# A change to a kernel

A Trainium2 kernel in Tile. Each change is traced through the code before it is run; then its result is given, and at the end why.

## The inputs

From the reference program:

~~~python
D_MODEL = 1024
BATCH = 1
SEQ = 1024
DEPTH = 2
CTX_LEN = 256
GRID_W = 64
Q_BLOCK = 128
ROPE_THETA = 10000.0
NORM_EPS = 1e-6
N_MIXERS = 2
GQA_HEADS = 16
GQA_KV_HEADS = 4
GQA_GROUP = GQA_HEADS // GQA_KV_HEADS
GQA_HEAD_DIM = 64
GQA_WIDTH = GQA_HEADS * GQA_HEAD_DIM
GQA_KV_WIDTH = GQA_KV_HEADS * GQA_HEAD_DIM
GQA_IN_COLS = 2 * GQA_KV_WIDTH + 2 * GQA_WIDTH
GQA_CTX_COLS = 2 * GQA_KV_WIDTH
MLA_HEADS = 16
MLA_NOPE = 64
MLA_ROPE = 32
MLA_V = 64
MLA_Q_LORA = 384
MLA_KV_LORA = 256
MLA_WIDTH = MLA_HEADS * MLA_V
MLA_CTX_COLS = MLA_KV_LORA + MLA_ROPE
MLA_IN_COLS = MLA_CTX_COLS + MLA_Q_LORA + MLA_WIDTH
kernel_name = "hybrid_gqa_mla_diffusion_block"
_drawn_inputs = setup_inputs
def setup_inputs(seed: int = 0) -> dict:
    key = jax.random.key(seed)
    ks = jax.random.split(key, 24)
    D = D_MODEL
    return {
        "x": _normal(ks[0], (BATCH, SEQ, D), 1.0),
        "c": _normal(ks[1], (BATCH, D), 1.0),
        "ctx": _normal(ks[2], (BATCH, CTX_LEN, D), 1.0),
        "c_ctx": _normal(ks[3], (D,), 1.0),
        "l0_w_mod": _normal(ks[4], (D, 3 * D), 0.5 * D ** -0.5),
        "l0_b_mod": _normal(ks[5], (3 * D,), 0.01),
        "l0_norm": _gain(ks[6], D),
        "l0_w_in": _normal(ks[7], (D, GQA_IN_COLS), D ** -0.5),
        "l0_q_norm": _gain(ks[8], GQA_HEAD_DIM),
        "l0_k_norm": _gain(ks[9], GQA_HEAD_DIM),
        "l0_w_out": _normal(ks[10], (GQA_WIDTH, D), GQA_WIDTH ** -0.5),
        "l1_w_mod": _normal(ks[11], (D, 3 * D), 0.5 * D ** -0.5),
        "l1_b_mod": _normal(ks[12], (3 * D,), 0.01),
        "l1_norm": _gain(ks[13], D),
        "l1_w_in": _normal(ks[14], (D, MLA_IN_COLS), D ** -0.5),
        "l1_kv_a_norm": _gain(ks[15], MLA_KV_LORA),
        "l1_w_kv_b": _normal(ks[16], (MLA_KV_LORA, MLA_HEADS * (MLA_NOPE + MLA_V)), MLA_KV_LORA ** -0.5),
        "l1_q_a_norm": _gain(ks[17], MLA_Q_LORA),
        "l1_w_q_b": _normal(ks[18], (MLA_Q_LORA, MLA_HEADS * (MLA_NOPE + MLA_ROPE)), MLA_Q_LORA ** -0.5),
        "l1_q_norm": _gain(ks[19], MLA_NOPE + MLA_ROPE),
        "l1_k_nope_norm": _gain(ks[20], MLA_NOPE),
        "l1_k_rope_norm": _gain(ks[21], MLA_ROPE),
        "l1_w_out": _normal(ks[22], (MLA_WIDTH, D), MLA_WIDTH ** -0.5),
    }
def setup_inputs(seed=0):
    import zlib
    import numpy as np
    out = dict(_drawn_inputs(seed))
    spreads = {}
    factors = {'ctx': 8.0,
     'c_ctx': 3.369,
     'l0_b_mod': 8.0,
     'l0_norm': 8.0,
     'l0_q_norm': 8.0,
     'l0_k_norm': 8.0,
     'l1_b_mod': 8.0,
     'l1_norm': 8.0,
     'l1_kv_a_norm': 8.0,
     'l1_q_a_norm': 8.0,
     'l1_w_q_b': 4.025,
     'l1_q_norm': 8.0,
     'l1_k_nope_norm': 8.0,
     'l1_k_rope_norm': 21.726}
    for name, (base, spread) in spreads.items():
        noise = np.random.default_rng([zlib.crc32(name.encode()), seed]).standard_normal(out[name].shape)
        drawn = base * np.exp(spread * noise) if base else spread * noise
        out[name] = __import__('jax').numpy.asarray(drawn.astype(out[name].dtype))
    for name, factor in factors.items():
        out[name] = (out[name] * factor).astype(out[name].dtype)
    return out
~~~

## The kernel

This version passes the check below. Parts that the changes do not touch are left out, as marked.

~~~python
from contextlib import ExitStack
import numpy as np
import concourse.bass as bass
import concourse.tile as tile
from concourse import mybir
from concourse.masks import make_identity
from concourse._compat import with_exitstack
F32 = mybir.dt.float32
F32R = mybir.dt.float32r
BF16 = mybir.dt.bfloat16
AF = mybir.ActivationFunctionType
ALU = mybir.AluOpType
AX = mybir.AxisListType
PSUM = bass.MemoryType.PSUM
DRAM = bass.MemoryType.DRAM
P = 128
D = 1024
KT = D // P
NL = 1024
NC = 256
NT = NL + NC
TL = NL // P
TT = NT // P
EPS = 1e-6
HALF = 512
def raw(ap):
    return ap.bitcast(F32)
@with_exitstack
def hybrid_kernel(ctx: ExitStack, tc: tile.TileContext, ins: dict, out: bass.AP, dbg=None):
    nc = tc.nc
    pe, act, dve, pool, sp = nc.tensor, nc.scalar, nc.vector, nc.gpsimd, nc.sync
    x_in = ins["x"][0]
    ctx_in = ins["ctx"][0]
# ... lines 34 to 40 stand in the diff
    pool.memset(mhalf, -0.5)
    x1d = dram.tile([NT, D], F32, name="x1d")
    gated = [dram.tile([2, D], F32, name=f"gated{i}") for i in range(2)]
    q0h = dram.tile([8, P, NT], F32, name="q0h")
    q0l = dram.tile([8, P, NT], F32, name="q0l")
# ... lines 46 to 56 left out
    sgd = [dram.tile([8, P, NT], F32, name="sgd0"), dram.tile([8, P, NL], F32, name="sgd1")]
    od = [dram.tile([8, P, NT], F32, name="od0"), dram.tile([8, P, NL], F32, name="od1")]
# ... lines 59 to 61 left out
    def mm3(ps, lh, ll, rh, rl, ks, first=True, last=True):
        ks = list(ks)
# ... lines 64 to 67 left out
    def staged(items, *stages):
        items = list(items)
        held = {}
        for t in range(len(items) + len(stages) - 1):
            for j, stage in enumerate(stages):
                i = t - j
                if 0 <= i < len(items):
                    held[i] = stage(items[i], held.get(i))
    def rstd_of(small, ss, n, tag):
        w = ss.shape[-1]
        ms = small.tile([P, w], F32, name=tag + "_ms", tag=tag + "_ms")
        dve.tensor_scalar(ms, ss, 1.0 / n, EPS, op0=ALU.mult, op1=ALU.add)
        rs = small.tile([P, w], F32, name=tag + "_rs", tag=tag + "_rs")
        pool.tensor_tensor(rs, ms, mhalf[:, :w], op=ALU.pow)
        return rs
    def ring_pair(dtype=F32R):
# ... lines 84 to 90 stand in the diff
        src = w[:, c0:c0 + cols].rearrange("(k p) n -> p k n", p=P)
        wid = min(cols, 1024)
        step = max(1, 1024 // cols)
        for k in range(0, kt, step):
            for c in range(0, cols, wid):
                n = min(step, kt - k)
                r = rawp.tile([P, 1024], F32, name="wraw", tag="wraw")
# ... lines 98 to 105 stand in the diff
    colsT = const.tile([P, 2, 32], F32, name="colsT")
# ... lines 107 to 145 stand in the diff
                sp.dma_start(brow[r:r + 1, :], ins[f"l{l}_b_mod"][2 * D:].rearrange("(o n) -> o n", o=1))
            pg = ps_mod.tile([4, 1024], F32, name="pg", tag="pm")[:2, :]
            for n in range(2):
                ns = slice(n * 512, (n + 1) * 512)
                pe.matmul(pg[:, ns], lhsT=fold, rhs=row[:, ns], start=True, stop=True)
            dve.tensor_add(brow, pg, brow)
            sp.dma_start(gated[l], brow)
            return
        t = ps_tp.tile([P, 512], F32, name="tp", tag="tp")
        for k in range(KT):
            pe.matmul(t[:, 2 * k:2 * k + 2], lhsT=row[:, k * P:(k + 1) * P], rhs=fold, start=True, stop=True)
        tv = t[:, :16].rearrange("p (k j) -> p k j", j=2)
        bias = colsT[:, l, 8 * sec:8 * sec + 8].unsqueeze(2).broadcast_to([P, KT, 2])
        if sec == 0:
            dve.tensor_tensor(Bv[l], tv, bias, op=ALU.add)
        else:
            nw = colsT[:, l, 24:32].unsqueeze(2).broadcast_to([P, KT, 2])
# ... lines 163 to 182 stand in the diff
        for k2 in range(KT // 2):
            t = ps_tp.tile([P, 512], F32, name="tp", tag="tp")
            for kk in range(2):
                for j in range(2):
                    k = 2 * k2 + kk
                    pe.transpose(t[:, kk * 256 + j * P: kk * 256 + (j + 1) * P], xs[j][:, k * P:(k + 1) * P], ident)
            h = tmpp.tile([P, 512], F32, name="hmod", tag="w512")
            for kk in range(2):
                k = 2 * k2 + kk
                dve.tensor_scalar(h[:, kk * 256:(kk + 1) * 256], t[:, kk * 256:(kk + 1) * 256],
                                  A[l][:, k, cond:cond + 1], Bv[l][:, k, cond:cond + 1], op0=ALU.mult, op1=ALU.add)
# ... lines 194 to 200 stand in the diff
        return (lambda k: hh[:, k, cs]), (lambda k: hl[:, k, cs])
    def alloc_hT(stl, stc, l):
        lat = stl.enter_context(tc.tile_pool(name=f"hlat{l}", bufs=1, reuse_waits="tile"))
        cxt = stc.enter_context(tc.tile_pool(name=f"hctx{l}", bufs=1, reuse_waits="tile"))
        return ((lat.tile([P, KT, NL], F32R, name="hh"), lat.tile([P, KT, NL], F32R, name="hl")),
                (cxt.tile([P, KT, NC], F32R, name="hhc"), cxt.tile([P, KT, NC], F32R, name="hlc")))
    def gate_slice(l, c, m, s0, n, w, hT, ps_mm, wk):
        hh, hl = hT[0 if s0 < NL else 1]
        hs = slice(s0 % NL, s0 % NL + n)
        ms = slice(m * P, (m + 1) * P)
        ps = ps_mm.tile([P, 512], F32, name="mm", tag="mm")
        mm3(ps[:, :n], lambda k: w[0][:, k, ms], lambda k: w[1][:, k, ms],
            lambda k: hh[:, k, hs], lambda k: hl[:, k, hs], range(KT))
        th = wk.tile([P, 512], F32, name="gth", tag="w512")
        act.activation(th[:, :n], ps[:, :n], AF.Tanh, scale=0.5)
        dve.scalar_tensor_tensor(th[:, :n], th[:, :n], 1.0, ps[:, :n], op0=ALU.add, op1=ALU.mult)
        sp.dma_start(sgd[l][4 * c + m, :, s0:s0 + n], th[:, :n])
    class Attention:
        def __init__(self, l, units, ops):
            self.l, self.units, self.ops = l, units, ops
            self.state = {}
            self.maxq, self.mainq = [], []
            for u in units:
                ms = [("lat", i) for i in range(8)] if u["kind"] == "lat" else []
                ms += [("ctx", 0), ("ctx", 1)]
# ... lines 226 to 238 stand in the diff
            self.vp = st.enter_context(tc.tile_pool(name=f"vp{l}", bufs=self.ops["vbufs"], reuse_waits="tile"))
            self.pp = st.enter_context(tc.tile_pool(name=f"pp{l}", bufs=3, reuse_waits="tile"))
            self.op = st.enter_context(tc.tile_pool(name=f"op{l}", bufs=2, reuse_waits="tile"))
            self.rd = st.enter_context(tc.tile_pool(name=f"rd{l}", bufs=4, space=DRAM))
            self.ps_s = st.enter_context(tc.tile_pool(name=f"pss{l}", bufs=2, space=PSUM, reuse_waits="tile"))
            self.ps_o = st.enter_context(tc.tile_pool(name=f"pso{l}", bufs=2, space=PSUM, reuse_waits="tile"))
        def load_v(self, u):
            key = (u["vg"], len(u["kts"]))
            if key not in self.vcache:
                vs = {}
                for kt in u["kts"]:
                    a = self.vp.tile([P, self.ops["vw"]], F32R, name="vh", tag="vh")
                    b = self.vp.tile([P, self.ops["vw"]], F32R, name="vl", tag="vl")
                    sp.dma_start(raw(a), vdh[self.l][u["vg"], kt])
# ... lines 253 to 297 left out
            ps = self.ps_s.tile([P, 1024], F32, name="st", tag="st")
# ... lines 299 to 310 left out
        def do_av(self, u, kt, ph, pl):
# ... lines 312 to 316 left out
            vh, vl = s["v"][kt]
            for src, v, f, e in ((ph, vh, True, False), (ph, vl, False, False), (pl, vh, False, True)):
                for n in range(2):
                    c0 = u["vcol"][n]
                    pe.matmul(s["av"][n], lhsT=v[:, c0:c0 + P], rhs=src[:, n * 512:(n + 1) * 512],
# ... lines 322 to 384 stand in the diff
            cond = 0 if tt < TL else 1
            if cond not in gb:
                gb[cond] = gp.tile([P, D], F32, name="gb", tag="gb")
                sp.dma_start(gb[cond], gated[l][cond:cond + 1, :].broadcast_to([P, D]))
            xt = xp.tile([P, D], F32, name="xt", tag="xt")
            sp.dma_start(xt, resid(tt))
            oh = op.tile([P, KT, P], F32R, name="oh", tag="oh")
            ol = op.tile([P, KT, P], F32R, name="ol", tag="ol")
            for ks in (slice(0, KT - 1), slice(KT - 1, KT)):
                sp.dma_start(raw(ol[:, ks, :]), od[l][ks, :, cs].rearrange("k p n -> p k n"))
                act.copy(oh[:, ks, :], raw(ol[:, ks, :]))
                dve.tensor_sub(ol[:, ks, :], raw(ol[:, ks, :]), raw(oh[:, ks, :]))
            ys = [ps_y.tile([P, 512], F32, name="y", tag="mm") for _ in range(2)]
            return oh, ol, xt, ys
        def mult(t, ks, first, last):
            oh, ol, xt, ys = t
            for n, (wh, wl) in enumerate(ws):
                mm3(ys[n], lambda k: oh[:, k, :], lambda k: ol[:, k, :],
                    lambda k: wh[:, k, :], lambda k: wl[:, k, :], ks, first, last)
        def add(tt, t):
            oh, ol, xt, ys = t
            cond = 0 if tt < TL else 1
            for n in range(2):
# ... lines 408 to 416 stand in the diff
            mult(ready[tt], range(KT - 1, KT), False, True)
            sink(tt, add(tt, ready[tt]))
        for tt in range(together, nt):
            t = load(tt)
            mult(t, range(KT), True, True)
            sink(tt, add(tt, t))
    w_in0 = ins["l0_w_in"]
    st0 = ExitStack()
    stP = ExitStack()
    ps_mm = stP.enter_context(tc.tile_pool(name="psmm0", bufs=3, space=PSUM, reuse_waits="tile"))
    stT = ExitStack()
    ps_tp = stT.enter_context(tc.tile_pool(name="pstp0", bufs=3, space=PSUM, reuse_waits="tile"))
    ps_mod = stT.enter_context(tc.tile_pool(name="psmod0", bufs=1, space=PSUM, reuse_waits="tile"))
    right = dict(side="right", reuse_waits="tile")
# ... lines 431 to 437 stand in the diff
    xs_all = {}
    def load_pair(pair):
        xs_all[pair] = []
        for j in range(2):
            tt = 2 * pair + j
            xt = xp.tile([P, D], F32, name="xt", tag="xt")
            src = x_in[tt * P:(tt + 1) * P, :] if tt < TL else ctx_in[(tt - TL) * P:(tt - TL + 1) * P, :]
            sp.dma_start(xt, src)
# ... lines 446 to 483 stand in the diff
        sq = wk.tile([P, 512], F32, name="sq", tag="w512")
        act.activation(sq[:, :n], ps, AF.Square)
        ss = small.tile([P, 8], F32, name="hss", tag="hss")
        dve.reduce_sum(ss[:, :nh], sq[:, :n].rearrange("p (h d) -> p h d", d=64), axis=AX.X)
        rs = rstd_of(small, ss[:, :nh], 64, f"h{nh}")
        pv = ps.rearrange("p (h d) -> p h d", d=64)
        t1 = wk.tile([P, 512], F32, name="t1", tag="w512")
        t1v = t1[:, :n].rearrange("p (h d) -> p h d", d=64)
# ... lines 492 to 503 left out
        dve.tensor_tensor(t1v, t1v, rs.unsqueeze(2).broadcast_to([P, nh, 64]), op=ALU.mult)
        return t1
    def head_store(qn, nh, tt, dst_h, dst_l, pair0):
        tp = ps_tp.tile([P, 512], F32, name="tp", tag="tp")
        npair = nh // 2
        for j in range(npair):
            pe.transpose(tp[:, j * P:(j + 1) * P], qn[:, j * P:(j + 1) * P], ident)
        th = sg2.tile([P, 4, P], F32R, name="th", tag="th")
        tl = sg2.tile([P, 4, P], F32R, name="tl", tag="tl")
        split(th[:, :npair, :], tl[:, :npair, :], tp[:, :npair * P].rearrange("p (a n) -> p a n", n=P))
        cs = slice(tt * P, (tt + 1) * P)
        sp.dma_start(dst_h[pair0:pair0 + npair, :, cs].rearrange("a p n -> p a n"), raw(th[:, :npair, :]))
        sp.dma_start(dst_l[pair0:pair0 + npair, :, cs].rearrange("a p n -> p a n"), raw(tl[:, :npair, :]))
    def proj_tile(tt, w, cols):
        ps = ps_mm.tile([P, 512], F32, name="mm", tag="mm")
        lh, ll = h_cols(hT, tt)
        mm3(ps[:, :cols], lh, ll, lambda k: w[0][:, k, :], lambda k: w[1][:, k, :], range(KT))
        return ps
    vsth = tab.tile([P, 4, 3, 64], F32R, name="vsth")
# ... lines 523 to 529 stand in the diff
        ps = proj_tile(tt, wkv, 512)
        kn = head_norm(ps[:, :256], 4, tt, tabs["k"])
        split(vsth[:, :, 1, :], vstl[:, :, 1, :], ps[:, 256:512].rearrange("p (h d) -> p h d", d=64))
        sp.dma_start(vdh[0][:, tt].rearrange("g p n -> p g n"), raw(vsth).rearrange("p g a b -> p g (a b)"))
        sp.dma_start(vdl[0][:, tt].rearrange("g p n -> p g n"), raw(vstl).rearrange("p g a b -> p g (a b)"))
        if tt % 2 == 0 and tt + 2 < TT:
# ... lines 536 to 556 stand in the diff
        r = slice(64 * (g % 2), 64 * (g % 2) + 64)
        lat = u["kind"] == "lat"
        if at.kcache.get("g") != g:
            KA = kp.tile([P, NT], F32R, name="KA", tag="KA")
            KB = kp.tile([65, NT], F32R, name="KB", tag="KB")
            ks = slice(0 if lat else NL, NT)
# ... lines 563 to 585 left out
        return dict(KA=KA, KB=KB, QA=QA, QB=QB, mq=QA, mk=KA, crow=QB[64:65, :])
    def l0_scores(s, kt):
        ks = slice(kt * P, (kt + 1) * P)
# ... lines 589 to 597 left out
    for g in (3, 0, 1, 2):
        units.append(dict(kind="ctx", g=g, vg=g, vcol=(64, 0), kts=[8, 9]))
    def gate_path(l, c, w, hT, nt, ps_mm, wk):
        for m in range(4):
            for s0 in range(0, nt, 512):
# ... lines 603 to 626 stand in the diff
        gp = st.enter_context(tc.tile_pool(name="gp0", bufs=1, **right))
# ... lines 628 to 637 stand in the diff
                sp.dma_start(x1d[tt * P:(tt + 1) * P, :], xt)
            norm_rows(xt, small)
            xs_of.setdefault(tt // 2, []).append(xt)
            if tt % 2 == 0:
# ... lines 642 to 651 stand in the diff
        mm3(ps[:, :cols], lh, ll, lambda k: w[0][:, k, :], lambda k: w[1][:, k, :], range(KT))
        return ps
    def bcast(tab, name, n):
        t = tab.tile([P, n], F32, name="bc_" + name)
        sp.dma_start(t, ins[name].rearrange("(o d) -> o d", o=1).broadcast_to([P, n]))
# ... lines 657 to 664 left out
        tab = st.enter_context(tc.tile_pool(name="tab1a", bufs=1, **right))
        wk = st.enter_context(tc.tile_pool(name="wk1b", bufs=6, **right))
        sg2 = st.enter_context(tc.tile_pool(name="stg1a", bufs=2, **right))
        latp = st.enter_context(tc.tile_pool(name="latp1a", bufs=3, **right))
        small = st.enter_context(tc.tile_pool(name="sml1b", bufs=3, **right))
# ... lines 670 to 709 left out
            tp = ps_tp.tile([P, 512], F32, name="tp", tag="tp")
# ... lines 711 to 751 left out
                tp = ps_tp.tile([P, 512], F32, name="tp", tag="tp")
                for j in range(4):
                    pe.transpose(tp[:, j * P:(j + 1) * P], kn[:, j * P:(j + 1) * P], ident)
                th = sg2.tile([P, 4, P], F32R, name="th", tag="th")
# ... lines 756 to 778 left out
        return dict(KH=KH, KL=KL, QH=QH, QL=QL, mq=QH[0:96, :], mk=KH[0:96, :], crow=QH[96:97, :])
    def l1_scores(s, kt):
        ks = slice(kt * P, (kt + 1) * P)
# ... lines 782 to 785 left out
    for p_ in range(8):
        ps_ = {}
        for par in range(2):
            h = 2 * p_ + par
            units.append(dict(kind="lat", h=h, pair=p_, pairst=ps_, par=par, vg=h // 4,
                              vcol=(192 * (h % 4 // 2) + 64 * par,) * 2, kts=list(range(TT))))
# ... lines 792 to 800 stand in the diff
        latp = st.enter_context(tc.tile_pool(name="latp1b", bufs=3, **right))
        small = st.enter_context(tc.tile_pool(name="sml1c", bufs=3, **right))
        w_qa = bcast(tab, "l1_q_a_norm", 384)
        w_q = bcast(tab, "l1_q_norm", 96)
        cosB, sinB = rope_tables(tab)
# ... lines 806 to 827 left out
            tp = ps_tp.tile([P, 512], F32, name="tp", tag="tp")
# ... lines 829 to 836 left out
        def q_expand(item, _):
# ... lines 838 to 844 left out
            for q4 in range(2):
# ... lines 846 to 858 left out
                t2 = small.tile([P, 4, 2, 2, 8], F32, name="qt2", tag="qt2")
                p5 = pv[:, :, 64:96].rearrange("p h (a s d) -> p h a s d", a=2, s=2)
                sv = swq[:, tt, :].rearrange("p (a s d) -> p a s d", a=2, s=2)
                for s_ in range(2):
# ... lines 863 to 869 stand in the diff
            w, c, tt = item
            cs = slice(tt * P, (tt + 1) * P)
            for q4 in range(2):
                h0 = 8 * c + 4 * q4
                tp = ps_tp.tile([P, 512], F32, name="tp", tag="tp")
                for j in range(4):
                    pe.transpose(tp[:96, j * P:(j + 1) * P], held[q4][:, j * 96:(j + 1) * 96], ident)
                th = sg2.tile([P, 4, P], F32R, name="th", tag="th")
                tl = sg2.tile([P, 4, P], F32R, name="tl", tag="tl")
                split(th[:96], tl[:96], tp[:96, :].rearrange("p (a n) -> p a n", n=P))
                sp.dma_start(q1h[h0:h0 + 4, :, cs].rearrange("a p n -> p a n"), raw(th[:96]))
                sp.dma_start(q1l[h0:h0 + 4, :, cs].rearrange("a p n -> p a n"), raw(tl[:96]))
# ... lines 882 to 917 stand in the diff
def _rope(rot_dim):
    f = np.float32
    row = np.repeat(np.arange(NL // 64, dtype=f), 64)
    col = np.tile(np.arange(64, dtype=f), NL // 64)
# ... lines 922 to 943 left out
~~~

## The check

Each version is built for the chip and then run in the instruction-level simulator with its race detector on. The run must end, and the outputs must be finite and agree with the reference within bounds. A version can fail by a data race, a semaphore race, a deadlock, NaN or inf, wrong values, a read of memory that it has not written, or a refusal by the build. The simulator fills memory that was never written with NaN and refuses most reads of bytes that still belong to an earlier tile. Tile gives a tile its slot at its first write; tiles of one tag take their slots in the order in which the code first writes them, while other ready work may be reordered; a deadlock over slots is found when the kernel is built. The race detector takes semaphore waits and drains, with what follows from them, as order. Queue order serves between TensorE's matmuls and transposes, except in the row-tile case below; on another engine it does not order a compute instruction's write after an earlier compute instruction's read, whatever the distance. It also counts as data races, when nothing orders them, two engines on one PSUM bank and 32-partition quadrant, reads included; two matmuls from different row tiles of one tiling mode into one bank and quadrant; and two Pool instructions in which different Q7 cores both read or both write the same 16 partitions, the cores being counted from each operand's start partition. A wait on an engine's compute instruction covers its earlier compute instructions. Most reads of SBUF or PSUM bytes last written under another tensor's name are refused, padding included.

## Change 1, to the kernel above

~~~diff
--- before.py
+++ after.py
@@ -34,7 +34,8 @@
     const = ctx.enter_context(tc.tile_pool(name="const", bufs=1))
     dram = ctx.enter_context(tc.tile_pool(name="dram", bufs=1, space=DRAM))
     ring = ctx.enter_context(tc.tile_pool(name="ring", bufs=2))
-    rawp = ctx.enter_context(tc.tile_pool(name="raw", bufs=2))
+    rawp = ctx.enter_context(tc.tile_pool(name="raw", bufs=3))
+    sm_pool = ctx.enter_context(tc.tile_pool(name="sm", bufs=3))
     ident = const.tile([P, P], F32, name="ident")
     make_identity(nc, ident)
     mhalf = const.tile([P, 8], F32, name="mhalf")
@@ -84,7 +85,12 @@
         a = ring.tile([P, 4096], dtype, name="wa", tag="wa")
         b = ring.tile([P, 4096], dtype, name="wb", tag="wb")
         return a, b
-    def load_weight(w, kt, c0, cols):
+    lo_turn = [0]
+    def sub_any(lo, a, b, share):
+        lo_turn[0] += 1
+        eng = dve if share and lo_turn[0] % share == 0 else pool
+        eng.tensor_sub(lo, a, b)
+    def load_weight(w, kt, c0, cols, share=2):
         a, b = ring_pair()
         wh = a[:, : kt * cols].rearrange("p (k n) -> p k n", n=cols)
         wl = b[:, : kt * cols].rearrange("p (k n) -> p k n", n=cols)
@@ -98,8 +104,9 @@
                 rv = r[:, : n * wid].rearrange("p (k n) -> p k n", n=wid)
                 ks, cs = slice(k, k + n), slice(c, c + wid)
                 sp.dma_start(rv, src[:, ks, cs])
-                act.copy(wh[:, ks, cs], rv)
-                pool.tensor_sub(wl[:, ks, cs], rv, raw(wh[:, ks, cs]))
+                for j in range(n):
+                    act.copy(wh[:, k + j, cs], rv[:, j, :])
+                    sub_any(wl[:, k + j, cs], rv[:, j, :], raw(wh[:, k + j, cs]), share)
         return wh, wl
     s4 = const.tile([P, KT, 4], F32R, name="s4")
     fold = const.tile([4, 2], F32, name="fold")
@@ -107,39 +114,49 @@
     A = [const.tile([P, KT, 2], F32, name=f"A{i}") for i in range(2)]
     Bv = [const.tile([P, KT, 2], F32, name=f"B{i}") for i in range(2)]
     def cond_setup(sb, ps):
-        rows = sb.tile([P, 1024], F32, name="condrows", tag="xt")[:80, :P]
-        sp.dma_start(rows[64:72, :], ins["c"][0].rearrange("(a p) -> a p", p=P))
-        sp.dma_start(rows[72:80, :], ins["c_ctx"].rearrange("(a p) -> a p", p=P))
-        for l in range(2):
-            sp.dma_start(rows[32 * l:32 * l + 24, :], ins[f"l{l}_b_mod"].rearrange("(a p) -> a p", p=P))
-            sp.dma_start(rows[32 * l + 24:32 * l + 32, :], ins[f"l{l}_norm"].rearrange("(a p) -> a p", p=P))
+        rows = sb.tile([P, 1024], F32, name="condrows", tag="xt")[:16, :P]
+        sp.dma_start(rows[0:8, :], ins["c"][0].rearrange("(a p) -> a p", p=P))
+        sp.dma_start(rows[8:16, :], ins["c_ctx"].rearrange("(a p) -> a p", p=P))
         dve.tensor_add(fold, ident[0:4, 0:2], ident[0:4, 2:4])
-        t = ps.tile([P, 512], F32, name="tp", tag="tp")
-        pe.transpose(t[:, :80], rows, ident[:80, :80])
-        dve.tensor_copy(colsT, t[:, :64].rearrange("p (l j) -> p l j", l=2))
+        t = ps.tile([P, 512], F32, name="tp", tag="tp")[:, :16]
+        pe.transpose(t, rows, ident[:16, :16])
         th = const.tile([P, 16], F32, name="condth")
-        act.activation(th, t[:, 64:80], AF.Tanh, scale=0.5)
+        act.activation(th, t, AF.Tanh, scale=0.5)
         u = const.tile([P, 16], F32, name="condu")
-        dve.scalar_tensor_tensor(u, th, 1.0, t[:, 64:80], op0=ALU.add, op1=ALU.mult)
+        dve.scalar_tensor_tensor(u, th, 1.0, t, op0=ALU.add, op1=ALU.mult)
         dve.tensor_scalar(u, u, 0.5, None, op0=ALU.mult)
         uv = u.rearrange("p (j k) -> p k j", k=KT)
         dve.tensor_copy(s4[:, :, 0:2], uv)
         dve.tensor_sub(s4[:, :, 2:4], uv, raw(s4[:, :, 0:2]))
-    def mod_section(l, sec, tiles, sb, ps_mod, ps_tp, lo_eng):
+    def cols_setup(sb, ps):
+        rows = sb.tile([P, 1024], F32, name="colrows", tag="xt")[:64, :P]
+        for l in range(2):
+            sp.dma_start(rows[32 * l:32 * l + 24, :], ins[f"l{l}_b_mod"].rearrange("(a p) -> a p", p=P))
+            sp.dma_start(rows[32 * l + 24:32 * l + 32, :], ins[f"l{l}_norm"].rearrange("(a p) -> a p", p=P))
+        t = ps.tile([P, 512], F32, name="tp", tag="tp")[:, :64]
+        pe.transpose(t, rows, ident[:64, :64])
+        dve.tensor_copy(colsT, t.rearrange("p (l j) -> p l j", l=2))
+    def mod_section(l, sec, tiles, sb, ps_mod, ps_tp, share):
         pm = ps_mod.tile([4, 1024], F32, name="pm", tag="pm")
         w = ins[f"l{l}_w_mod"]
         for k in range(KT):
-            r, hi, lo = tiles(k)
-            sp.dma_start(r, w[k * P:(k + 1) * P, sec * D:(sec + 1) * D])
-            act.copy(hi, r)
-            lo_eng.tensor_sub(lo, r, raw(hi))
-            for src in (hi, lo):
-                for n in range(2):
-                    ns = slice(n * 512, (n + 1) * 512)
-                    pe.matmul(pm[:, ns], lhsT=s4[:, k, :], rhs=src[:, ns],
-                              start=(k == 0 and src is hi), stop=(k == KT - 1 and src is lo))
+            c0 = 0
+            while c0 < D:
+                r, hi, lo = tiles()
+                wid = r.shape[1]
+                sp.dma_start(r, w[k * P:(k + 1) * P, sec * D + c0:sec * D + c0 + wid])
+                act.copy(hi, r)
+                sub_any(lo, r, raw(hi), share)
+                for src in (hi, lo):
+                    for n in range(0, wid, 512):
+                        pe.matmul(pm[:, c0 + n:c0 + n + 512], lhsT=s4[:, k, :], rhs=src[:, n:n + 512],
+                                  start=(k == 0 and src is hi), stop=(k == KT - 1 and src is lo))
+                c0 += wid
+                yield
         row = sb.tile([P, 1024], F32, name="modrow", tag="xt")[:4, :]
-        act.copy(row, pm)
+        for n in range(2):
+            ns = slice(n * 512, (n + 1) * 512)
+            (act.copy if n else dve.tensor_copy)(row[:, ns], pm[:, ns])
         if sec == 2:
             brow = sb.tile([P, 1024], F32, name="modbrow", tag="xt")[:2, :]
             for r in range(2):
@@ -163,20 +180,20 @@
             s1 = const.tile([P, KT, 2], F32, name="mods1", tag="mods1")
             dve.tensor_tensor(s1, tv, bias, op=ALU.add)
             dve.scalar_tensor_tensor(A[l], s1, 1.0, nw, op0=ALU.add, op1=ALU.mult)
-    def mod_in_ring(l, sec, sb, ps_mod, ps_tp):
-        a, b = ring_pair()
-        def tiles(k):
-            r = rawp.tile([P, 1024], F32, name="wraw", tag="wraw")
-            ns = slice((k % 4) * 1024, (k % 4 + 1) * 1024)
-            return r, a[:, ns], b[:, ns]
-        mod_section(l, sec, tiles, sb, ps_mod, ps_tp, pool)
+    def mod_sections(which, *args):
+        for l, sec in which:
+            yield from mod_section(l, sec, *args)
+            yield
+    def drain(gen):
+        for _ in gen:
+            pass
     def norm_rows(xt, small):
         junk = small.tile([P, D], BF16, name="junk", tag="junk", bufs=1)
         ss = small.tile([P, 1], F32, name="xss", tag="xss")
         act.activation(junk, xt, AF.Square, accum_out=ss)
         rs = rstd_of(small, ss, D, "x")
         dve.tensor_scalar(xt, xt, rs, None, op0=ALU.mult)
-    def modulate(l, pair, xs, hT, ps_tp, tmpp):
+    def modulate(l, pair, xs, hT, ps_tp, tmpp, share=2):
         cond = 1 if pair == 4 else 0
         hh, hl = hT[cond]
         cs = slice(0, 256) if cond else slice(pair * 256, pair * 256 + 256)
@@ -194,7 +211,7 @@
             hv = h.rearrange("p (k n) -> p k n", k=2)
             hi = hh[:, 2 * k2:2 * k2 + 2, cs]
             act.copy(hi, hv)
-            pool.tensor_sub(hl[:, 2 * k2:2 * k2 + 2, cs], hv, raw(hi))
+            sub_any(hl[:, 2 * k2:2 * k2 + 2, cs], hv, raw(hi), share)
     def h_cols(hT, tt):
         hh, hl = hT[0 if tt < TL else 1]
         cs = slice((tt % TL) * P, (tt % TL + 1) * P)
@@ -226,13 +243,15 @@
                 self.maxq += [(u, m, i == 0, i == len(ms) - 1) for i, m in enumerate(ms)]
                 self.mainq += [(u, kt) for kt in u["kts"]]
             self.mi = 0
+            self.step = 0
+            self.deferred = []
             self.vcache = {}
             self.kcache = {}
+            self.sm = sm_pool
         def open_early(self, st):
             l = self.l
             self.kp = st.enter_context(tc.tile_pool(name=f"kp{l}", bufs=2, side="right", reuse_waits="tile"))
             self.qp = st.enter_context(tc.tile_pool(name=f"qp{l}", bufs=self.ops["qbufs"], side="right", reuse_waits="tile"))
-            self.sm = st.enter_context(tc.tile_pool(name=f"sm{l}", bufs=3, side="right", reuse_waits="tile"))
             self.ps_m = st.enter_context(tc.tile_pool(name=f"psm{l}", bufs=1, space=PSUM, side="right", reuse_waits="tile"))
         def open_late(self, st):
             l = self.l
@@ -322,63 +341,88 @@
                               start=first and f, stop=last and e)
             if last:
                 self.finish(u)
+        def later(self, *stages):
+            for gap, fn in stages:
+                self.deferred.append((self.step + gap, fn))
+        def run_deferred(self, upto):
+            due = sorted((d for d in self.deferred if d[0] <= upto), key=lambda d: d[0])
+            self.deferred = [d for d in self.deferred if d[0] > upto]
+            for d in due:
+                d[1]()
         def finish(self, u):
             l, op, sm = self.l, self.op, self.sm
-            s = self.state[id(u)]
+            s = self.state.pop(id(u))
+            lat = u["kind"] == "lat"
             o = op.tile([P, 1024], F32, name="os", tag="os", bufs=3)
             for n in range(2):
                 act.copy(o[:, n * 512:(n + 1) * 512], s["av"][n])
             cs = sm.tile([P, 8], F32, name="cs", tag="cs")
-            cr = sm.tile([P, 8], F32, name="cr", tag="cr")
-            rrow = self.rd.tile([1, 1024], F32, name="rrow", tag="rrow")
-            if u["kind"] == "lat":
+            if lat:
                 par, ps_ = u["par"], u["pairst"]
                 sr = 64 if par == 0 else 0
+                sl = slice(0, 64) if par == 0 else slice(64, 128)
                 sp.dma_start(cs, o[sr:sr + 1, :])
-                dve.reciprocal(cr, cs)
-                sp.dma_start(rrow.rearrange("o (a b) -> (o a) b", a=P), cr)
                 if par == 0:
                     ps_["rb"] = op.tile([P, 1024], F32, name="rb", tag="rb")
                     ps_["sg"] = op.tile([P, 1024], F32, name="sg", tag="sg")
                     sp.dma_start(ps_["sg"], sgd[l][u["pair"], :, :NL])
                 rb, sg = ps_["rb"], ps_["sg"]
-                sl = slice(0, 64) if par == 0 else slice(64, 128)
-                sp.dma_start(rb[sl, :], rrow.broadcast_to([64, 1024]))
-                pool.tensor_mul(rb[sl, :], rb[sl, :], sg[sl, :])
-                pool.tensor_mul(o[sl, :], o[sl, :], rb[sl, :])
-                sp.dma_start(od[l][u["pair"], sl, :NL], o[sl, :])
             else:
+                g = u["g"]
                 sp.dma_start(cs[0:64, :], o[64:65, 0:512])
                 sp.dma_start(cs[64:128, :], o[0:1, 512:1024])
+                rb = op.tile([P, 1024], F32, name="rb", tag="rb")
+                sg = op.tile([P, 1024], F32, name="sg", tag="sg")
+                sp.dma_start(sg[:, :512].rearrange("p (a n) -> p a n", a=2),
+                             sgd[l][2 * g:2 * g + 2, :, NL:].rearrange("a p n -> p a n"))
+            rrow = self.rd.tile([1, 1024], F32, name="rrow", tag="rrow")
+            def invert():
+                cr = sm.tile([P, 8], F32, name="cr", tag="cr")
                 dve.reciprocal(cr, cs)
                 sp.dma_start(rrow.rearrange("o (a b) -> (o a) b", a=P), cr)
-                rb = op.tile([P, 1024], F32, name="rb", tag="rb")
-                sg = op.tile([P, 1024], F32, name="sg", tag="sg")
-                g = u["g"]
-                sp.dma_start(sg[:, :512].rearrange("p (a n) -> p a n", a=2),
-                             sgd[l][2 * g:2 * g + 2, :, NL:].rearrange("a p n -> p a n"))
-                for h in range(2):
-                    sl = slice(64 * h, 64 * h + 64)
-                    sp.dma_start(rb[sl, :512], rrow[:, h * 512:(h + 1) * 512].broadcast_to([64, 512]))
-                pool.tensor_mul(rb[:, :512], rb[:, :512], sg[:, :512])
-                for h in range(2):
-                    sl = slice(64 * h, 64 * h + 64)
-                    ov = o[sl, h * 512:(h + 1) * 512]
-                    pool.tensor_mul(ov, ov, rb[sl, :512])
-                    sp.dma_start(od[l][2 * g:2 * g + 2, sl, NL:].rearrange("a p n -> p a n"),
-                                 ov.rearrange("p (a n) -> p a n", a=2))
+            def spread():
+                if lat:
+                    sp.dma_start(rb[sl, :], rrow.broadcast_to([64, 1024]))
+                else:
+                    for h in range(2):
+                        sp.dma_start(rb[64 * h:64 * h + 64, :512],
+                                     rrow[:, h * 512:(h + 1) * 512].broadcast_to([64, 512]))
+            def scale():
+                if lat:
+                    pool.tensor_mul(rb[sl, :], rb[sl, :], sg[sl, :])
+                    pool.tensor_mul(o[sl, :], o[sl, :], rb[sl, :])
+                else:
+                    pool.tensor_mul(rb[:, :512], rb[:, :512], sg[:, :512])
+                    for h in range(2):
+                        hs = slice(64 * h, 64 * h + 64)
+                        ov = o[hs, h * 512:(h + 1) * 512]
+                        pool.tensor_mul(ov, ov, rb[hs, :512])
+            def store():
+                if lat:
+                    sp.dma_start(od[l][u["pair"], sl, :NL], o[sl, :])
+                else:
+                    for h in range(2):
+                        hs = slice(64 * h, 64 * h + 64)
+                        sp.dma_start(od[l][2 * g:2 * g + 2, hs, NL:].rearrange("a p n -> p a n"),
+                                     o[hs, h * 512:(h + 1) * 512].rearrange("p (a n) -> p a n", a=2))
+            self.later((1, invert), (2, spread), (3, scale), (5, store))
         def run(self, lead):
             prev = None
             for i, (u, kt) in enumerate(self.mainq):
+                self.step = i
                 if kt == u["kts"][0]:
                     self.load_v(u)
                 p = self.do_scores(u, kt)
                 self.advance(i + 1 + lead)
                 if prev is not None:
                     self.do_av(*prev)
+                self.run_deferred(i)
                 prev = (u, kt, *p)
+            self.step += 1
             self.do_av(*prev)
-    def out_proj(l, ws, resid, sink, nt, op, xp, gp, ps_y, together):
+        def flush(self):
+            self.run_deferred(1 << 30)
+    def out_proj(l, ws, resid, sink, nt, op, xp, gp, ps_y, together, started):
         gb = {}
         def load(tt):
             cs = slice(tt * P, (tt + 1) * P)
@@ -408,9 +452,10 @@
                 ns = slice(n * 512, (n + 1) * 512)
                 yt = op.tile([P, 512], F32, name="yt", tag="yt")
                 dve.tensor_mul(yt, ys[n], gb[cond][:, ns])
-                pool.tensor_add(xt[:, ns], xt[:, ns], yt)
+                (dve if n else pool).tensor_add(xt[:, ns], xt[:, ns], yt)
             return xt
         ready = [load(tt) for tt in range(together)]
+        started()
         for t in ready:
             mult(t, range(KT - 1), True, False)
         for tt in range(together):
@@ -431,7 +476,7 @@
     stR = ExitStack()
     tab = stR.enter_context(tc.tile_pool(name="tab0", bufs=1, **right))
     xp = stR.enter_context(tc.tile_pool(name="xp0", bufs=4, **right))
-    wk = stR.enter_context(tc.tile_pool(name="wk0", bufs=6, **right))
+    wk = stR.enter_context(tc.tile_pool(name="wk0", bufs=5, **right))
     sg2 = stR.enter_context(tc.tile_pool(name="stg0", bufs=2, **right))
     small = stR.enter_context(tc.tile_pool(name="sml0", bufs=3, **right))
     cond_setup(xp, ps_tp)
@@ -446,38 +491,39 @@
             norm_rows(xt, small)
             xs_all[pair].append(xt)
     with tc.tile_pool(name="modw", bufs=1, reuse_waits="tile") as mp:
-        def mod_tiles(k):
+        def mod_tiles():
             return (mp.tile([P, 1024], F32, name="mraw", tag="mraw", bufs=8),
                     mp.tile([P, 1024], F32R, name="mhi", tag="mhi", bufs=4),
                     mp.tile([P, 1024], F32R, name="mlo", tag="mlo", bufs=4))
-        mod_section(0, 0, mod_tiles, xp, ps_mod, ps_tp, dve)
-        mod_section(0, 1, mod_tiles, xp, ps_mod, ps_tp, dve)
+        gen = mod_section(0, 0, mod_tiles, xp, ps_mod, ps_tp, 1)
+        for _ in range(KT - 1):
+            next(gen)
+        cols_setup(xp, ps_tp)
+        drain(gen)
+        gen = mod_section(0, 1, mod_tiles, xp, ps_mod, ps_tp, 1)
+        for _ in range(4):
+            next(gen)
         load_pair(0)
+        drain(gen)
     hT = alloc_hT(st0, st0, 0)
     wkv = load_weight(w_in0, KT, 0, 512)
-    cosT = tab.tile([P, TL, 64], F32, name="cosT")
-    sinT = tab.tile([P, TL, 64], F32, name="sinT")
-    sp.dma_start(cosT, ins["rope_cos0"].rearrange("(t p) d -> p t d", p=P))
-    sp.dma_start(sinT, ins["rope_sin0"].rearrange("(t p) d -> p t d", p=P))
-    tabs = {}
-    for nm in ("k", "q"):
-        w = tab.tile([P, 64], F32, name=f"w_{nm}")
+    modulate(0, 0, xs_all[0], hT, ps_tp, wk, 1)
+    def rope_gain(nm, tp_):
+        cw = tp_.tile([P, TL, 64], F32, name=f"cw_{nm}")
+        sw = tp_.tile([P, TL, 64], F32, name=f"sw_{nm}")
+        w = tp_.tile([P, 64], F32, name=f"w_{nm}")
+        sp.dma_start(cw, ins["rope_cos0"].rearrange("(t p) d -> p t d", p=P))
+        sp.dma_start(sw, ins["rope_sin0"].rearrange("(t p) d -> p t d", p=P))
         sp.dma_start(w, ins[f"l0_{nm}_norm"].rearrange("(o d) -> o d", o=1).broadcast_to([P, 64]))
-        if nm == "q":
-            cw, sw = cosT, sinT
-        else:
-            cw = tab.tile([P, TL, 64], F32, name=f"cw_{nm}")
-            sw = tab.tile([P, TL, 64], F32, name=f"sw_{nm}")
-        tabs[nm] = (cw, sw, w)
-    for nm in ("k", "q"):
-        cw, sw, w = tabs[nm]
-        pool.tensor_mul(cw, cosT, w.unsqueeze(1).broadcast_to([P, TL, 64]))
+        pool.tensor_mul(cw, cw, w.unsqueeze(1).broadcast_to([P, TL, 64]))
         for h in range(2):
             for s_ in range(2):
                 o_ = h * 32 + s_ * 16
                 i_ = h * 32 + (1 - s_) * 16
-                pool.tensor_mul(sw[:, :, o_:o_ + 16], sinT[:, :, o_:o_ + 16],
+                pool.tensor_mul(sw[:, :, o_:o_ + 16], sw[:, :, o_:o_ + 16],
                                 w[:, i_:i_ + 16].unsqueeze(1).broadcast_to([P, TL, 16]))
+        return cw, sw, w
+    tabs = {"k": rope_gain("k", tab)}
     def head_norm(ps, nh, tt, tabset):
         cw, sw, w = tabset
         n = nh * 64
@@ -523,7 +569,6 @@
     vstl = tab.tile([P, 4, 3, 64], F32R, name="vstl")
     pool.memset(raw(vsth), 2.0)
     pool.memset(raw(vstl), 0.0)
-    modulate(0, 0, xs_all[0], hT, ps_tp, wk)
     def kv_stage(tt, _):
         if tt % 2 == 0 and tt + 2 < TT:
             load_pair(tt // 2 + 1)
@@ -536,21 +581,35 @@
             modulate(0, tt // 2 + 1, xs_all[tt // 2 + 1], hT, ps_tp, wk)
         return kn
     staged(range(TT), kv_stage, lambda tt, kn: head_store(kn, 4, tt, k0h, k0l, 0))
+    wq0 = load_weight(w_in0, KT, 512, 512)
+    stR.close()
+    stR = ExitStack()
+    tabs["q"] = rope_gain("q", stR.enter_context(tc.tile_pool(name="tabq0", bufs=1, **right)))
+    wk = stR.enter_context(tc.tile_pool(name="wk0q", bufs=7, **right))
+    sg2 = stR.enter_context(tc.tile_pool(name="stg0q", bufs=2, **right))
+    small = stR.enter_context(tc.tile_pool(name="sml0q", bufs=3, **right))
+    mp = stR.enter_context(tc.tile_pool(name="modw2", bufs=2, **right))
+    xp = stR.enter_context(tc.tile_pool(name="modx", bufs=2, **right))
+    def mod_tiles2():
+        return (mp.tile([P, 512], F32, name="mraw", tag="mraw"),
+                mp.tile([P, 512], F32R, name="mhi", tag="mhi"),
+                mp.tile([P, 512], F32R, name="mlo", tag="mlo"))
+    mods = mod_sections(((0, 2), (1, 0), (1, 1), (1, 2)), mod_tiles2, xp, ps_mod, ps_tp, 2)
     def q_chunk(c, w):
-        staged(range(TT), lambda tt, _: head_norm(proj_tile(tt, w, 512), 8, tt, tabs["q"]),
-               lambda tt, qn: head_store(qn, 8, tt, q0h, q0l, 4 * c))
-    wq0 = load_weight(w_in0, KT, 512, 512)
-    mod_in_ring(0, 2, xp, ps_mod, ps_tp)
+        def first(tt, _):
+            r = head_norm(proj_tile(tt, w, 512), 8, tt, tabs["q"])
+            for _ in range(4):
+                next(mods, None)
+            return r
+        staged(range(TT), first, lambda tt, qn: head_store(qn, 8, tt, q0h, q0l, 4 * c))
     q_chunk(0, wq0)
     wq1 = load_weight(w_in0, KT, 1024, 512)
-    mod_in_ring(1, 0, xp, ps_mod, ps_tp)
     q_chunk(1, wq1)
+    drain(mods)
     wg0 = load_weight(w_in0, KT, 1536, 512)
-    mod_in_ring(1, 1, xp, ps_mod, ps_tp)
-    wg1 = load_weight(w_in0, KT, 2048, 512)
-    mod_in_ring(1, 2, xp, ps_mod, ps_tp)
     stR.close()
     stT.close()
+    wg1 = load_weight(w_in0, KT, 2048, 512)
     def l0_load(u, at):
         qp, kp = at.qp, at.kp
         g = u["g"]
@@ -603,24 +662,25 @@
                 gate_slice(l, c, m, s0, min(512, nt - s0), w, hT, ps_mm, wk)
     at = Attention(0, units, dict(scale=0.125, load=l0_load, scores=l0_scores, qbufs=3, vbufs=13, vw=192))
     stE = ExitStack()
+    with tc.tile_pool(name="wkg0a", bufs=4, **right) as wkg:
+        gate_path(0, 0, wg0, hT, NT, ps_mm, wkg)
     at.open_early(stE)
-    with tc.tile_pool(name="wkg0", bufs=4, **right) as wkg:
-        gate_path(0, 0, wg0, hT, NT, ps_mm, wkg)
+    with tc.tile_pool(name="wkg0b", bufs=2, **right) as wkg:
         at.advance(12)
         gate_path(0, 1, wg1, hT, NT, ps_mm, wkg)
     stP.close()
     st0.close()
-    wo = [load_weight(ins["l0_w_out"], KT, 512 * n, 512) for n in range(2)]
-    with ExitStack() as stL:
-        at.open_late(stL)
-        at.run(12)
+    wo = [load_weight(ins["l0_w_out"], KT, 512 * n, 512, 0) for n in range(2)]
+    stL = ExitStack()
+    at.open_late(stL)
+    at.run(12)
     stE.close()
     w_in1 = ins["l1_w_in"]
     stl, stc, stP = ExitStack(), ExitStack(), ExitStack()
-    hT = alloc_hT(stl, stc, 1)
-    ps_mm = stP.enter_context(tc.tile_pool(name="psmm1", bufs=4, space=PSUM, reuse_waits="tile"))
     stT = ExitStack()
-    ps_tp = stT.enter_context(tc.tile_pool(name="pstp1", bufs=4, space=PSUM, reuse_waits="tile"))
+    rpsum = dict(space=PSUM, side="right", reuse_waits="tile")
+    ps_mm = stP.enter_context(tc.tile_pool(name="psmm1", bufs=4, **rpsum))
+    ps_tp = stT.enter_context(tc.tile_pool(name="pstp1", bufs=4, **rpsum))
     with ExitStack() as st:
         op = st.enter_context(tc.tile_pool(name="opp0", bufs=2, **right))
         xp = st.enter_context(tc.tile_pool(name="xpp0", bufs=4, **right))
@@ -628,10 +688,11 @@
         wk = st.enter_context(tc.tile_pool(name="wk1a", bufs=3, **right))
         small = st.enter_context(tc.tile_pool(name="sml1a", bufs=3, **right))
         hold = []
+        hT1 = []
         def flush(upto):
             while len(hold) >= upto and hold:
                 pair, xs = hold.pop(0)
-                modulate(1, pair, xs, hT, ps_tp, wk)
+                modulate(1, pair, xs, hT1[0], ps_tp, wk)
         xs_of = {}
         def sink0(tt, xt):
             if tt < TL:
@@ -642,10 +703,15 @@
                 flush(1)
             else:
                 hold.append((tt // 2, xs_of[tt // 2]))
+        def started0():
+            at.flush()
+            stL.close()
+            hT1.append(alloc_hT(stl, stc, 1))
         def resid0(tt):
             return x_in[tt * P:(tt + 1) * P, :] if tt < TL else ctx_in[(tt - TL) * P:(tt - TL + 1) * P, :]
-        out_proj(0, wo, resid0, sink0, TT, op, xp, gp, ps_mm, 1)
+        out_proj(0, wo, resid0, sink0, TT, op, xp, gp, ps_mm, 1, started0)
         flush(1)
+    hT = hT1[0]
     def proj1(tt, w, cols):
         ps = ps_mm.tile([P, 512], F32, name="mm", tag="mm")
         lh, ll = h_cols(hT, tt)
@@ -792,9 +858,6 @@
     at = Attention(1, units, dict(scale=float(96 ** -0.5), load=l1_load, scores=l1_scores, qbufs=2, vbufs=12, vw=384))
     stE = ExitStack()
     with ExitStack() as st:
-        KQ_EARLY = True
-        stE.enter_context(ExitStack())
-        at.open_sb = None
         tab = st.enter_context(tc.tile_pool(name="tab1b", bufs=1, **right))
         wk = st.enter_context(tc.tile_pool(name="wk1c", bufs=6, **right))
         sg2 = st.enter_context(tc.tile_pool(name="stg1b", bufs=2, **right))
@@ -863,7 +926,7 @@
                     dve.tensor_tensor(t2[:, :, :, s_, :], p5[:, :, :, 1 - s_, :],
                                       sv[:, :, s_, :].unsqueeze(1).broadcast_to([P, 4, 2, 8]), op=ALU.mult)
                 pool.tensor_add(t1v[:, :, 64:96], t1v[:, :, 64:96], t2.rearrange("p h a s d -> p h (a s d)"))
-                pool.tensor_tensor(t1v, t1v, rs.unsqueeze(2).broadcast_to([P, 4, 96]), op=ALU.mult)
+                dve.tensor_tensor(t1v, t1v, rs.unsqueeze(2).broadcast_to([P, 4, 96]), op=ALU.mult)
                 held.append(t1)
             return held
         def q_store(item, held):
@@ -882,36 +945,42 @@
         wqb = load_weight(ins["l1_w_q_b"], 3, 0, 768)
         wg = load_weight(w_in1, KT, 672, 512)
         slices = [(m, s0) for m in range(4) for s0 in (0, 512)]
-        def gate_step(item, _=None):
-            tt = item[2]
-            m, s0 = slices[tt]
-            gate_slice(1, 0, m, s0, 512, wg, hT, ps_mm, wk)
-            return _
-        staged([(wqb, 0, tt) for tt in range(TL)], q_expand, gate_step, q_store)
+        def gate_step(c, w, n):
+            def step(item, held):
+                if item[2] < n:
+                    m, s0 = slices[item[2]]
+                    gate_slice(1, c, m, s0, 512, w, hT, ps_mm, wk)
+                return held
+            return step
+        staged([(wqb, 0, tt) for tt in range(TL)], q_expand, gate_step(0, wg, 8), q_store)
         wqb1 = load_weight(ins["l1_w_q_b"], 3, 768, 768)
         wg1 = load_weight(w_in1, KT, 1184, 512)
-        staged([(wqb1, 1, tt) for tt in range(TL)], q_expand, q_store)
+        staged([(wqb1, 1, tt) for tt in range(TL)], q_expand, gate_step(1, wg1, 4), q_store)
     stT.close()
     at.open_early(stE)
     with tc.tile_pool(name="wkg1", bufs=4, **right) as wkg:
         at.advance(6)
-        gate_path(1, 1, wg1, hT, NL, ps_mm, wkg)
+        for m, s0 in slices[4:]:
+            gate_slice(1, 1, m, s0, 512, wg1, hT, ps_mm, wkg)
         at.advance(11)
     stP.close()
     stl.close()
-    wo = [load_weight(ins["l1_w_out"], KT, 512 * n, 512) for n in range(2)]
-    with ExitStack() as stL:
-        at.open_late(stL)
-        at.run(11)
+    wo = [load_weight(ins["l1_w_out"], KT, 512 * n, 512, 0) for n in range(2)]
+    stL = ExitStack()
+    at.open_late(stL)
+    at.run(11)
     stE.close()
     with ExitStack() as st:
         op = st.enter_context(tc.tile_pool(name="opp1", bufs=3, **right))
         xp = st.enter_context(tc.tile_pool(name="xpp1", bufs=3, **right))
         gp = st.enter_context(tc.tile_pool(name="gp1", bufs=1, **right))
-        ps_y = st.enter_context(tc.tile_pool(name="psy1", bufs=6, space=PSUM, reuse_waits="tile"))
+        ps_y = st.enter_context(tc.tile_pool(name="psy1", bufs=6, **rpsum))
         def sink1(tt, xt):
             sp.dma_start(out[0, tt * P:(tt + 1) * P, :], xt)
-        out_proj(1, wo, lambda tt: x1d[tt * P:(tt + 1) * P, :], sink1, TL, op, xp, gp, ps_y, 3)
+        def started1():
+            at.flush()
+            stL.close()
+        out_proj(1, wo, lambda tt: x1d[tt * P:(tt + 1) * P, :], sink1, TL, op, xp, gp, ps_y, 3, started1)
 _INS = ["x", "c", "ctx", "c_ctx", "l0_w_mod", "l0_b_mod", "l0_norm", "l0_w_in", "l0_q_norm", "l0_k_norm", "l0_w_out",
         "l1_w_mod", "l1_b_mod", "l1_norm", "l1_w_in", "l1_kv_a_norm", "l1_w_kv_b", "l1_q_a_norm", "l1_w_q_b",
         "l1_q_norm", "l1_k_nope_norm", "l1_k_rope_norm", "l1_w_out"]
~~~

### Trace

1. Hunks in order.
- `rawp` goes to 3 slots; a global `sm_pool` is added.
- `sub_any` picks dve or pool; `load_weight` splits per k row.
- `cond_setup` is cut to 16 rows; `cols_setup` takes 64 rows.
- `mod_section` becomes a generator.
- `modulate` gains `share`.
- `Attention` gains `step` and `deferred`; `finish` is cut into invert, spread, scale and store.
- `out_proj` gains `started`.
- The start, rope tables and q chunks are reordered.
- `stL` stays open into `out_proj`; psmm1, pstp1 and psy1 move to the right side.
- Layer 1 gates are interleaved.

2. `load_weight`: with cols 512, step is 2 and n is 2. Trip k=0 writes `wh[:, 0, cs]` and `wh[:, 1, cs]`, each followed by its subtraction; the last trip is k=6, rows 6 and 7. With cols 768, wid is 768, step is 1 and n is 1. All operands are SBUF, legal for pool and dve. Every row of wh and wl is covered.

3. `cond_setup`: rows 0:16 are filled by two DMAs of 8 and transposed into 16 columns. `u` is read as (j k), j=2, k=8, which matches the row order. `colsT` is now written by `cols_setup`. Is it read earlier? The first reader is `bias` in section (0,0), after all k trips; the code takes 7 `next` calls, runs `cols_setup`, then drains. Closed by `cols_setup(xp, ps_tp)` standing before `drain(gen)`.

4. `mod_section`: with tiles of 1024, c0=0 covers n=0 and 512. With tiles of 512, c0=0 gives bank 0 of `pm` and c0=512 gives bank 1. `start` falls at k=0 on hi only, once per bank, so no second start clears a live sum. Four sections of 16 yields plus one each make 68 steps. `first` calls 4 per trip, 20 trips, 80 in all, so the generator ends before `drain(mods)`. `stR.close()` follows that drain, so `xp` and `mp` are still open for it. Section 2 uses `brow` and `row`, two tiles of "xt" in a pool of 2; `gated` is stored before the next section reuses them.

5. `row` is copied by dve for bank 0 and act for bank 1. Does this collide? The two engines read different banks, and the writes are disjoint columns of `row`. No conflict.

6. `rope_gain`: `sw` is scaled in place, each 16-column group by its own w slice, four groups covering 64 columns once. The q table is opened after `kv_stage` ends, before any `q_chunk`. Each version loads its own copy.

7. Slots in `finish`, layer 0. Let the last latent unit finish at step N. Context units finish at N+2, N+4, N+6, N+8. "os" has 3 slots: the third context unit at N+6 needs the latent tile, whose store came at N+5. "sg" has 2: the second context unit at N+4 needs the pair's, read last at N+3. "rb" is first written two steps after finish, N+6 for the second context unit, later still. `rrow` lives from +1 to +2. All close on the program order of `run_deferred(i)` after `do_av`.

8. Reads of `od[0]`: `load(0)` reads columns 0:128 of all 8 pairs before `started0`. The last latent store is due at N+5; the last `run_deferred` in the loop is at N+7, because the final `do_av` runs at N+8. So the latent data is stored in time. The context columns are all stored once `at.flush()` has run, before `load(8)`. Layer 0 closes.

9. The same question for `od[1]`. Its units are `for p_ in range(8)`, `for par in range(2)`, 16 latent units of 10 key tiles, 160 trips. `mainq` ends at i=159; the last unit, pair 7 par 1, finishes in the `do_av(*prev)` after the loop, at step 160. Its stages are due at 161, 162, 163 and 165. No `run_deferred` follows in `run`; only `at.flush()` runs them, and that is in `started1`.

10. In `out_proj`, `ready = [load(tt) for tt in range(together)]` comes before `started()`, with together=3. `load` does both slices, `slice(0, KT - 1)` and `slice(KT - 1, KT)`, from `od[l][ks, :, cs]`. So tiles 0, 1 and 2 read `od[1][7, 64:128, 0:384]` before the store `od[l][u["pair"], sl, :NL]` with sl 64:128 has been traced. Could the dependency tracking fix this? It keeps program order: the later store becomes a write after a read. `od[1]` is its own DRAM tile, written only by these stores, so nothing earlier filled those bytes. Pair 7 par 0 finished at 150 and stored at 155, so partitions 0:64 are sound. The other half is unwritten.

11. Does the value matter? `act.copy(oh...)` and the subtraction take it at once, and `mult(ready[tt], range(KT - 1, KT), ...)` multiplies k=7 into the output. The value there goes into out rows 0:384.

12. Space while `stL` is open in layer 1, in bytes: ring 65536, raw 12288, vp 12·2·1536=36864, op 28672; pp probably 24576, its tile shapes left out. That is 167936. Right: oh and ol 24576, xt 12288, gb 4096, which makes 208896; yt adds 6144, giving 215040 against about 212992. PSUM also has psy1's 6 banks beside the pools in `stL`, 4 of them in pss. `yt` and the first PSUM writes come only after `stL.close()`. If whole pools are reserved at opening, the build refuses this; if slots are given at first write, it can fit. The printed lines do not settle it.

13. Layer 1 gates: `gate_step(0, wg, 8)` covers 8 slices; `gate_step(1, wg1, 4)` and `slices[4:]` cover the other 8. `held` passes through to `q_store`. Sound.

14. Weighing: the early read of `od[1]` holds on every schedule, because program order itself is wrong. The build's space is the rival and would be met sooner if pools reserve eagerly. The forecast is a read of never-written DRAM in layer 1's first three output tiles, with NaN as its consequence.

Verdict before the run: it reads memory that it has not written, or goes out of bounds (chance of passing: 4 in 100).

### Result

The version was refused by the build.

~~~text
ValueError: Not enough space for pool "psmm1" with 8 kb per partition, max_allocated=0 in MemoryType.PSUM. There was 2 banks left
  Pool allocated at kernel.py:682
  line 1010, in kernel: hybrid_kernel(tc, aps, out)
~~~

## Trying a fix

"psmm1" asks for 8 kb per partition: 4 slots of one 2 KiB bank. The message leaves it 2 of 8 banks. The change replaced `with ExitStack() as stL` by a stack closed only in `started0`, so pss0 (two slots of [P, 1024] F32, 4 banks) and pso0 (likely 2 banks) are still held when `load(0)` takes its "mm" tiles. Moving psmm1 to the right side frees nothing. The deferred stages use no PSUM, so these two pools can close at the end of `run` while SBUF stays for the flush. The left side is then free; there psmm1 can close under psm1. psy1 has the same slip. Steps 9 and 10 hold too: layer 1's flush must precede `load`.

~~~diff
--- before.py
+++ after.py
@@ -260,6 +260,7 @@
             self.op = st.enter_context(tc.tile_pool(name=f"op{l}", bufs=2, reuse_waits="tile"))
             self.rd = st.enter_context(tc.tile_pool(name=f"rd{l}", bufs=4, space=DRAM))
-            self.ps_s = st.enter_context(tc.tile_pool(name=f"pss{l}", bufs=2, space=PSUM, reuse_waits="tile"))
-            self.ps_o = st.enter_context(tc.tile_pool(name=f"pso{l}", bufs=2, space=PSUM, reuse_waits="tile"))
+            self.psum_late = ExitStack()
+            self.ps_s = self.psum_late.enter_context(tc.tile_pool(name=f"pss{l}", bufs=2, space=PSUM, reuse_waits="tile"))
+            self.ps_o = self.psum_late.enter_context(tc.tile_pool(name=f"pso{l}", bufs=2, space=PSUM, reuse_waits="tile"))
         def load_v(self, u):
             key = (u["vg"], len(u["kts"]))
@@ -421,4 +422,5 @@
             self.step += 1
             self.do_av(*prev)
+            self.psum_late.close()
         def flush(self):
             self.run_deferred(1 << 30)
@@ -679,5 +681,5 @@
     stl, stc, stP = ExitStack(), ExitStack(), ExitStack()
     stT = ExitStack()
-    rpsum = dict(space=PSUM, side="right", reuse_waits="tile")
+    rpsum = dict(space=PSUM, reuse_waits="tile")
     ps_mm = stP.enter_context(tc.tile_pool(name="psmm1", bufs=4, **rpsum))
     ps_tp = stT.enter_context(tc.tile_pool(name="pstp1", bufs=4, **rpsum))
@@ -970,4 +972,6 @@
     at.open_late(stL)
     at.run(11)
+    at.flush()
+    stL.close()
     stE.close()
     with ExitStack() as st:
@@ -978,8 +982,5 @@
         def sink1(tt, xt):
             sp.dma_start(out[0, tt * P:(tt + 1) * P, :], xt)
-        def started1():
-            at.flush()
-            stL.close()
-        out_proj(1, wo, lambda tt: x1d[tt * P:(tt + 1) * P, :], sink1, TL, op, xp, gp, ps_y, 3, started1)
+        out_proj(1, wo, lambda tt: x1d[tt * P:(tt + 1) * P, :], sink1, TL, op, xp, gp, ps_y, 3, lambda: None)
 _INS = ["x", "c", "ctx", "c_ctx", "l0_w_mod", "l0_b_mod", "l0_norm", "l0_w_in", "l0_q_norm", "l0_k_norm", "l0_w_out",
         "l1_w_mod", "l1_b_mod", "l1_norm", "l1_w_in", "l1_kv_a_norm", "l1_w_kv_b", "l1_q_a_norm", "l1_w_q_b",
~~~

After `run`, pss and pso are gone, so psmm1 and pstp1 fill exactly 8 banks and psy1 takes 6. Layer 1 stores its last half pair before any tile reads it, and its projection no longer shares SBUF with `stL`. Layer 0 keeps its flush inside `out_proj`. The remaining risk is layer 0's SBUF once `hT` is allocated, roughly 211000 of about 212,800 bytes, and races that the refusal hid in the deferred stages. A pass is somewhat likelier than not. Chance of passing: 62 in 100.

The patched version was refused by the build.

~~~text
ValueError: Not enough space for pool "op1" with 28 kb per partition, max_allocated=0 in MemoryType.SB. There was 24.5 kb per partition left
  Pool allocated at kernel.py:260
  line 1011, in kernel: hybrid_kernel(tc, aps, out)
~~~

### A second try, on top of the first

The first fault is gone: layer 0 passes its PSUM and SBUF, and the build now stops in layer 1 at a fault it hid. "op1" needs 28 kb: "os" three slots of 4 kb, "rb" and "sg" two each, so 12 + 8 + 8. The message leaves it 24.5 kb. Beside it lie ring, raw, vp1, pp1, kp1 and qp1. The change raised `rawp` from 2 to 3 slots of 4 kb; with 2 there were 28.5 kb, and it fitted. Either that line or an equal saving is needed. Layer 1 finishes a unit every 10 steps and stores "os" five steps later, so two slots serve there; layer 0's context units, two steps apart, keep three. Cutting "os" for layer 1 keeps the deeper `rawp`.

~~~diff
--- before.py
+++ after.py
@@ -355,5 +355,5 @@
             s = self.state.pop(id(u))
             lat = u["kind"] == "lat"
-            o = op.tile([P, 1024], F32, name="os", tag="os", bufs=3)
+            o = op.tile([P, 1024], F32, name="os", tag="os", bufs=2 if l else 3)
             for n in range(2):
                 act.copy(o[:, n * 512:(n + 1) * 512], s["av"][n])
~~~

Pool op1 falls to 24 kb against 24.5 kb. A slot of "os" is rewritten 20 steps after its unit finished and 15 after its store was traced, so no deadlock over slots follows; the last unit's store comes in `at.flush()`. Layer 1's projection opens after `stL` has closed and has ample space. What stays open is the run itself: data races between deferred stages and their neighbours, which two refusals have kept out of sight. Chance of passing: 72 in 100.

The patched version passed the check.

The pass bears out both space faults and cures them: the banks are really freed, and "os" keeps enough slots. Nothing ran on a chip. Neither layer 1's flush nor the pools' move back to the left side was tested alone. Nor is "an equal saving" needed: 3.5 kb suffice. The tiles of `pso0` and the forecast's SBUF total rest on left-out lines, though the 2 banks that the first message leaves beside `pss0`'s 4 give `pso0` its 2.

## Why change 1 failed

A pool must find its whole size free while every pool still open keeps its own, in PSUM and in SBUF alike; the two refusals show it, and the Trainium skill's PSUM page gives 8 banks of 2 KiB. Before the change, the `with` block ended `stL` ahead of the projection's pools, and the smaller `rawp` left the attention just enough SBUF.

The second rule is that a slot added to a global pool is paid for in every later phase, so the tightest phase decides. Fewer slots elsewhere are safe if each reuse comes after the old tile's last use in program order, which layer 1's spacing of units gives.

The early read of `od[1]` is a third fault: a load cannot wait for a store traced after it. The patched version traces the flush first.

On a chip. The build refuses this version, so no program exists and nothing reaches a chip.

The trace in hindsight. Step 12 went wrong. It asked the right question, "PSUM also has psy1's 6 banks beside the pools in `stL`, 4 of them in pss", but only for layer 1, and left it open: "if slots are given at first write, it can fit". That branch takes a tile's slot within a pool for the pool's own space.

No step counted the banks at the layer 0 place; the "Layer 0 closes" of step 8 holds for the `od[0]` reads alone. There `pss0`, `psmm1` and `pstp1` come to 12 banks against 8, even without `pso0`.

Step 1 noted the third `rawp` slot, but the SBUF tally of step 12 was taken at the output projection, after `stE.close()`. The place that the second message names comes earlier: `at.open_late(stL)` in layer 1, where kp1 and qp1 are still open; no step totalled it.

Step 14 ranked the `od[1]` read first, although it had said that a space refusal would be met sooner if pools reserve eagerly. Steps 9 and 10 hold: the last unit's store is traced after the loads. The build masked that fault, and no run showed it by itself.

To carry over. When a change keeps a pool's `ExitStack` open past its old close, or adds a slot to a global pool, list every pool open at each later `tile_pool` line and add whole pools against 8 PSUM banks and the SBUF limit, whatever the order of first writes.
